# A change to a kernel

A Trainium2 kernel in Tile. Each change is traced through the code before it is run; then its result is given, and at the end why.

## The inputs

From the reference program:

~~~python
D_MODEL = 1024
BATCH = 1
SEQ = 1024
DEPTH = 2
CHUNK = 64
Q_BLOCK = 128
N_MIXERS = 2
N_A = (DEPTH + 1) // 2
N_B = DEPTH // 2
MLA_HEADS = 8
MLA_NOPE = 128
MLA_ROPE = 64
MLA_V = 128
MLA_Q_RANK = 384
MLA_KV_RANK = 256
MLA_IN = MLA_Q_RANK + MLA_KV_RANK + MLA_ROPE
ROPE_THETA = 10000.0
DIFF_HEADS = 8
DIFF_HEAD_DIM = 64
DIFF_V = 2 * DIFF_HEAD_DIM
DIFF_IN = 3 * DIFF_HEADS * 2 * DIFF_HEAD_DIM
D_FF = -(-8 * D_MODEL // (3 * 256)) * 256
ALPHA = (2 * DEPTH) ** 0.25
BETA = (8 * DEPTH) ** -0.25
LN_EPS = 1e-5
RMS_EPS = 1e-6
NEG_BIG = -1e30
kernel_name = "hybrid_mla_diffattn_deepnorm_encoder"
_drawn_inputs = setup_inputs
def setup_inputs(seed: int = 0) -> dict:
    key = jax.random.key(seed)
    ks = jax.random.split(key, 24)
    n = jax.random.normal
    f = jnp.float32
    d = D_MODEL
    return {
        "x": n(ks[0], (BATCH, SEQ, d), f),
        "mla_w_in": n(ks[1], (N_A, d, MLA_IN), f) * d ** -0.5,
        "mla_g_q": 1.0 + 0.02 * n(ks[2], (N_A, MLA_Q_RANK), f),
        "mla_g_kv": 1.0 + 0.02 * n(ks[3], (N_A, MLA_KV_RANK), f),
        "mla_w_uq": n(ks[4], (N_A, MLA_Q_RANK, MLA_HEADS * (MLA_NOPE + MLA_ROPE)), f) * MLA_Q_RANK ** -0.5,
        "mla_w_ukv": n(ks[5], (N_A, MLA_KV_RANK, MLA_HEADS * (MLA_NOPE + MLA_V)), f) * MLA_KV_RANK ** -0.5,
        "mla_w_o": n(ks[6], (N_A, MLA_HEADS * MLA_V, d), f) * (MLA_HEADS * MLA_V) ** -0.5 * BETA,
        "diff_w_in": n(ks[7], (N_B, d, DIFF_IN), f) * d ** -0.5,
        "diff_lam_q1": 0.1 * n(ks[8], (N_B, DIFF_HEAD_DIM), f),
        "diff_lam_k1": 0.1 * n(ks[9], (N_B, DIFF_HEAD_DIM), f),
        "diff_lam_q2": 0.1 * n(ks[10], (N_B, DIFF_HEAD_DIM), f),
        "diff_lam_k2": 0.1 * n(ks[11], (N_B, DIFF_HEAD_DIM), f),
        "diff_g_sub": 1.0 + 0.02 * n(ks[12], (N_B, DIFF_V), f),
        "diff_w_o": n(ks[13], (N_B, DIFF_HEADS * DIFF_V, d), f) * (DIFF_HEADS * DIFF_V) ** -0.5 * BETA,
        "ln_mix_g": 1.0 + 0.02 * n(ks[14], (DEPTH, d), f),
        "ln_mix_b": 0.02 * n(ks[15], (DEPTH, d), f),
        "ffn_w_gu": n(ks[16], (DEPTH, d, 2 * D_FF), f) * d ** -0.5,
        "ffn_w_down": n(ks[17], (DEPTH, D_FF, d), f) * D_FF ** -0.5 * BETA,
        "ln_ffn_g": 1.0 + 0.02 * n(ks[18], (DEPTH, d), f),
        "ln_ffn_b": 0.02 * n(ks[19], (DEPTH, d), f),
    }
def setup_inputs(seed=0):
    import zlib
    import numpy as np
    out = dict(_drawn_inputs(seed))
    spreads = {}
    factors = {'mla_g_q': 8.0, 'mla_g_kv': 8.0, 'diff_lam_k1': 8.0, 'diff_lam_q2': 8.0, 'diff_g_sub': 8.0}
    for name, (base, spread) in spreads.items():
        noise = np.random.default_rng([zlib.crc32(name.encode()), seed]).standard_normal(out[name].shape)
        drawn = base * np.exp(spread * noise) if base else spread * noise
        out[name] = __import__('jax').numpy.asarray(drawn.astype(out[name].dtype))
    for name, factor in factors.items():
        out[name] = (out[name] * factor).astype(out[name].dtype)
    return out
~~~

## The kernel

This version passes the check below. Parts that the changes do not touch are left out, as marked.

~~~python
import itertools
import math
from contextlib import ExitStack
import concourse.bass as bass
import concourse.tile as tile
from concourse import mybir
from concourse._compat import with_exitstack
F32 = mybir.dt.float32
F32R = mybir.dt.float32r
AF = mybir.ActivationFunctionType
ALU = mybir.AluOpType
PSUM = bass.MemoryType.PSUM
DRAM = bass.MemoryType.DRAM
P = 128
S = 1024
D = 1024
NTB = S // P
KD = D // P
H = 8
# ... lines 20 to 26 left out
ALPHA = 4.0 ** 0.25
LN_EPS = 1e-5
RMS_EPS = 1e-6
MLA_SCALE = float(192.0 ** -0.5)
LAMBDA_INIT = 0.8 - 0.6 * math.exp(-0.3)
BIGF = 3.0e38
PS_BUFS = (4, 2, 2)
# ... lines 34 to 39 stand in the diff
    tc: tile.TileContext,
    x,
    xt_in,
    w_in_a,
    w_a1,
    w_a2,
# ... lines 46 to 53 stand in the diff
    lam_k2,
    g_sub,
    w_o_b,
    ln_mix_g,
    ln_mix_b,
    w_gu,
# ... lines 60 to 69 left out
):
    nc = tc.nc
    V, A, G, T = nc.vector, nc.scalar, nc.gpsimd, nc.tensor
# ... lines 73 to 79 left out
    wp = ctx.enter_context(tc.tile_pool(name="wp", bufs=3))
    big = ctx.enter_context(tc.tile_pool(name="big", bufs=5))
    ps, ps_bufs, ps_stack = None, None, None
    def banks(name, bufs):
# ... lines 84 to 87 left out
        ps = ps_stack.enter_context(tc.tile_pool(name=name, bufs=1, space=PSUM, reuse_waits="tile"))
    banks("ps0", PS_BUFS_A)
    dr = ctx.enter_context(tc.tile_pool(name="dr", bufs=1, space=DRAM))
# ... lines 91 to 94 left out
    def f32(t):
        return t.bitcast(F32)
    def big_tile(name, dt=F32R):
        return big.tile([P, 2, 1024], dt, tag="big", name=name)
    def ps_s(name):
        return ps.tile([P, 512], F32, tag="s", bufs=ps_bufs[0], name=name)
    def ps_m(name):
        return ps.tile([P, 512], F32, tag="m", bufs=ps_bufs[1], name=name)
    def ps_t(name):
# ... lines 104 to 108 left out
    def load_w(src, cols, name, hi=None, lo=None, eng=None, raw=None, ins=False):
        if raw is None:
            raw = wp.tile([P, 1024], F32, tag="wr", bufs=2, name=f"r_{name}")
        nc.sync.dma_start(raw[:, :cols], src)
        if hi is None:
            hi = wp.tile([P, 1024], F32R, tag="wh", name=f"h_{name}")
            lo = wp.tile([P, 1024], F32R, tag="wl", name=f"l_{name}")
        A.copy(hi[:, :cols], raw[:, :cols])
        j = (eng or G).tensor_tensor(lo[:, :cols], raw[:, :cols], f32(hi[:, :cols]), ALU.subtract)
        return (hi, j.ins) if ins else (hi, lo)
    def mm3(ps_out, pairs):
        n = len(pairs)
        for i, (lh, ll, rh, rl) in enumerate(pairs):
            T.matmul(ps_out, lh, rh, start=(i == 0), stop=False)
            T.matmul(ps_out, lh, rl, start=False, stop=False)
            T.matmul(ps_out, ll, rh, start=False, stop=(i == n - 1))
    def tr(ps_out, in_):
        T.transpose(ps_out, in_, ident)
# ... lines 127 to 130 left out
    def behind(i, j):
        tc.add_manual_dep(
            i, j.name,
            mybir.DependencyInfo(mybir.DependencyClass.NoSync, mybir.DependencyReason.DATA),
            reason="kept in program order",
        )
    def layer_norm(z, sums, junk, y, g, b, name, dst, n=1):
        nmu = small(f"nmu_{name}", 2)
        V.tensor_scalar(nmu[:, 0:1], sums[:, 0:1], sums[:, 1:2], -1.0 / (32 * D), ALU.add, ALU.mult)
        V.tensor_scalar(nmu[:, 1:2], sums[:, 0:1], sums[:, 1:2], -1.0 / D, ALU.add, ALU.mult)
        ssq = small(f"ssq_{name}", 2)
        squares = [
            A.activation(
                junk[i], z[:, i * 512:(i + 1) * 512], AF.Square,
                bias=nmu[:, 0:1], scale=1.0 / 32, accum_out=ssq[:, i:i + 1],
# ... lines 146 to 148 left out
        centred = V.scalar_tensor_tensor(y, z, nmu[:, 1:2], g, ALU.add, ALU.mult)
        ve = small(f"ve_{name}")
        V.tensor_scalar(ve, ssq[:, 0:1], ssq[:, 1:2], LN_EPS, ALU.add, ALU.add)
        rs = small(f"rs_{name}")
        scaled = G.tensor_tensor(rs, ve, mhalf[:, 0:1], ALU.pow)
        for i in range(n):
            c = slice(i * D // n, (i + 1) * D // n)
# ... lines 156 to 178 stand in the diff
        nb = 1 if n <= 512 else 2
        w = n // nb
        l = lp.tile([P, 1024], F32, tag="l", name=f"l_{name}")
        mx = BIGF
        for b in range(nb):
            s = ps_s(f"s_{name}_{b}")
            ks = slice(b * w, (b + 1) * w)
            for j, (lh, rh) in enumerate(q_pass):
                T.matmul(s[:, :w], lh, rh[:, ks], start=(j == 0), stop=(j == len(q_pass) - 1))
            bv = s_bias[:, 896 - P * i + b * w:896 - P * i + (b + 1) * w]
            m = small(f"mx_{name}_{b}")
            V.tensor_tensor_reduce(l[:, ks], s[:, :w], bv, -scale, mx, ALU.add, ALU.min, m)
            mx = m
        sm = small(f"sm_{name}")
        ends["exp"] = A.activation(l[:, :n], l[:, :n], AF.Exp, bias=mx, scale=-1.0, accum_out=sm).ins
# ... lines 194 to 196 left out
    def transpose_block(ptp, pts, l, i, name):
        qc = (i % 2) * P
        for jq in range(i // 4 + 1):
            nj = min(4, i + 1 - 4 * jq)
            pt = ps_t(f"pt_{name}_{jq}")
# ... lines 202 to 204 left out
            for jp in range(2 * jq, 2 * jq + (nj + 1) // 2):
                n = min(2, i + 1 - 2 * jp)
                if i % 2 == 0:
                    pts[jp] = tuple(
                        ptp.tile([P, 2, 256], F32R, tag=f"pt{c}", name=f"pt{c}_{name}_{jp}") for c in "hl"
                    )
                src = pt[:, (jp % 2) * 256:(jp % 2) * 256 + n * P].rearrange("p (j q) -> p j q", j=n)
# ... lines 212 to 214 left out
    def pv_group(pts, g, v_of, name):
        po = ps_o(f"o_{name}")
        nj = 2 * g + 2
        for j in range(nj):
            hi, lo = pts[j // 2]
            vh, vl = v_of(j)
            c = slice(P, 256) if j == nj - 1 else slice(0, 256)
            first, last = j == 0, j == nj - 1
            for a, b, st, sp_ in ((vh, hi, first, False), (vh, lo, False, False), (vl, hi, False, last)):
                T.matmul(po[:, c], a, b[:, j % 2, c], start=st, stop=sp_, skip_group_check=True)
        return po
    def attention(score, turn, mix, fill, la, hp):
        blocks = [(h, i) for h in range(H - 1) for i in range(NTB)] + [(H - 1, i) for i in LAST_ORDER]
        for fn in fill.get(-1, ()):
# ... lines 229 to 242 left out
    def out_proj(side, w_o, o_dram, x_src, x_dst, lng, lnb, xo):
        with tc.tile_pool(name="op0", bufs=2, side=side, reuse_waits="tile") as pool:
# ... lines 245 to 258 left out
                raw = wp.tile([P, 1024], F32, tag="wr", bufs=2, name=f"r_wo0_{h}")
# ... lines 260 to 302 left out
    class OutProj:
        HEADS = H - 2
        def __init__(self, side, w_dr, o_dram, o_here, x_src, x_dst, scale):
            self.st = ExitStack()
            self.pool = self.st.enter_context(tc.tile_pool(name="op1", bufs=2, side=side, reuse_waits="tile"))
# ... lines 308 to 350 left out
        def split(self, tb, hs, o):
            oh, ol = (t[:, hs] for t in self.oh[tb])
            A.activation(oh, o, AF.Copy, scale=self.scale)
            V.scalar_tensor_tensor(ol, o, self.scale, f32(oh), ALU.mult, ALU.subtract)
        def product(self, tb, nh, heads, stop):
            if (tb, nh) not in self.m:
                where = ps_t if (nh and tb not in LAST_ORDER[:2]) or (tb, heads[0]) == (LAST_ORDER[1], self.HEADS) else ps_m
# ... lines 358 to 384 left out
        def rest(self, lng, lnb, xo):
# ... lines 386 to 402 left out
    def raw_x(y, xo, tb, name):
        c = slice((tb % 4) * P, (tb % 4) * P + P)
        pvs = []
        for kh in range(2):
            pt = ps_s(f"xTp_{name}_{kh}")
            for k in range(4):
                tr(pt[:, k * P:(k + 1) * P], y[:, (4 * kh + k) * P:(4 * kh + k + 1) * P])
            pv = pt.rearrange("p (k t) -> p k t", k=4)
            pvs.append(pv)
            if tb >= 4:
                hi, lo = (t[:, :, c] for t in xo[kh, 0])
                A.copy(hi, pv)
                V.tensor_tensor(lo, pv, f32(hi), ALU.subtract)
                A.copy(xo["r", kh, 0][:, :, c], pv)
        if tb < 4:
            b11, b12, b21, b22 = (xo["r", k, t][:, :, c] for k in range(2) for t in range(2))
            V.tensor_tensor(b12, pvs[0], b11, ALU.subtract)
            A.copy(b22, pvs[1])
            V.tensor_tensor(b11, b22, pvs[0], ALU.subtract)
            V.tensor_tensor(b21, b21, pvs[1], ALU.subtract)
            V.tensor_tensor(b21, b21, b12, ALU.add)
    def new_x(pools, name):
        xo = {}
        for kh in range(2):
            xo[kh, 0] = [
                pools[0].tile([P, 4, 512], F32R, tag=f"x{p}{kh}", name=f"x{p}{kh}_{name}", bufs=1) for p in "hl"
            ]
        for tag, pool, keys in (("ra", pools[1], ((1, 0), (1, 1))), ("rb", pools[2], ((0, 0), (0, 1)))):
            for kh, th in keys:
                xo["r", kh, th] = pool.tile([P, 4, 512], F32, tag=tag, name=f"xr{kh}{th}_{name}", bufs=2)
        return xo
    def split(dst, src, eng):
        hi, lo = dst
# ... lines 436 to 441 stand in the diff
        where = wp if tag in ("wh", "wl") else pool
        t = where.tile([P, 2, 512], F32R, tag=tag, name=f"op_{name}", bufs=6 if pool is where else 3)
        turns["last"] = split((t[:, 0], t[:, 1]), src, eng)
        return t
    def swap(side):
        return "left" if side == "right" else "right"
    def ffn(side, xo, xst, pending, layer, x_src, x_dst, lng, lnb, next_x, spare=()):
        nm = f"f{layer}"
        h_dr = [dr.tile([7, P, 4, 512], F32, name=f"h_dr{layer}_{g}") for g in range(3)]
        xst[2].close()
        st = ExitStack()
# ... lines 453 to 458 stand in the diff
        pg_dr = dr.tile([npre // 2, P, 4, 512], F32, name=f"pg_dr{layer}")
        def p1g0(n):
            t, i = (tmp[n], 2) if n in tmp and n > 1 else (pg[n // 2], 2 * (n % 2))
            return t[:, i], t[:, i + 1]
        def product(o, w, x, first):
            for k in range(4):
                kc = slice(k * P, (k + 1) * P)
                for a, b in ((0, 0), (0, 1), (1, 0)):
                    T.matmul(
                        o, w[:, a, kc], x[b][:, k, :], start=(first and k == 0 and (a, b) == (0, 0)),
                        stop=(k == 3 and a == 1), skip_group_check=True,
                    )
        def load(n):
            if n in r or n >= NFF:
                return
            r[n] = big_tile(f"gr{layer}_{n}", F32).rearrange("p a (b c) -> p (a b) c", b=2)
            nc.sync.dma_start(r[n], w_gu[layer, order[n]])
# ... lines 476 to 478 left out
            t = wp.tile([P, 2, 512], F32, tag="wr", name=f"gp{layer}_{n}", bufs=2)
# ... lines 480 to 482 left out
        begun = set()
        def prepare(n, pr):
# ... lines 485 to 498 left out
                s3 = wp.tile([P, 2, 512], F32, tag="wr", name=f"s3_{layer}_{n}", bufs=2)[:, 0]
                V.tensor_tensor(s3, a22, a11, ALU.subtract)
            src, eng = {
# ... lines 502 to 555 left out
        def activations(n, u2, u3, p1, g0):
            j, kh = n // 2, n % 2
# ... lines 558 to 578 left out
        for n in range(4):
            load_pre(n, G if n < 2 else V)
# ... lines 581 to 585 left out
        gates(2)
        r11, r12, r21, r22 = (xo["r", k, t] for k, t in ((0, 0), (0, 1), (1, 0), (1, 1)))
        xs = {}
        for key, where in (("t2", pool), ("t1", pool), ("b22", pool), ("t3", pool), ("t4", pool4)):
            xs[key] = [
                where.tile([P, 4, 512], F32R, tag=f"{key}{p}", name=f"{key}{p}_{nm}") for p in "hl"
# ... lines 592 to 597 stand in the diff
        ahead = 4
        for k in range(4):
            part("t1", k, r12, V)
        load_pre(4, V)
        for k in range(4):
            part("b22", k, r22, V)
# ... lines 604 to 606 left out
        for u in stream[:2]:
            prepare(*u)
        for k in range(4):
            V.tensor_tensor(r22[:, k], r22[:, k], r12[:, k], ALU.subtract)
            part("t2", k, r22, V)
        for u in stream[2:ahead]:
            prepare(*u)
        for k in range(4):
            part("t3", k, r11, V)
        for k in range(4):
            part("t4", k, r21, V)
        for i, u in enumerate(stream):
# ... lines 619 to 626 stand in the diff
        st = ExitStack()
        pool = st.enter_context(tc.tile_pool(name=f"fd{layer}", bufs=1, side=side, reuse_waits="tile"))
        stx = ExitStack()
        poolh = stx.enter_context(tc.tile_pool(name=f"fh{layer}", bufs=2, side=swap(side), reuse_waits="tile"))
        poolx = stx.enter_context(tc.tile_pool(name=f"fx{layer}", bufs=1, side=swap(side), reuse_waits="tile"))
        z, sums = {}, {}
        lo_half, hi_half = slice(0, 512), slice(512, 1024)
        groups = ((0, 4), (4, 8), (8, 11))
        tags = ("wh", "o", "wl", "o")
        tt = {
            j: poolx.tile([P, 2, 512], F32, tag=f"tt{j}", name=f"tt{layer}_{j}")
            for j in (range(11) if swap(side) == "left" else reversed(range(11)))
        }
        chain, in_order, banks_read = [], [], []
        def load_down(dst, src):
            i = nc.sync.dma_start(dst, src).ins
# ... lines 643 to 654 left out
        def w_block(kh, cs, name):
            for gi, (j0, j1) in enumerate(groups):
                r = big_tile(f"rw{layer}_{name}_{gi}", F32).rearrange("p a (b c) -> p (a b) c", b=2)
                src = w_dn[layer, 11 * kh + j0:11 * kh + j1, :, cs].rearrange("f p c -> p f c")
# ... lines 659 to 661 left out
        def unit(src, name, eng=G, tags=tags):
# ... lines 663 to 706 left out
        def added(half, cs, o, tb, acc=None, scale=1.0):
# ... lines 708 to 712 left out
        def finish(tb, junk, y=None):
# ... lines 714 to 721 left out
        for tb in range(4):
            z[tb] = pool.tile([P, D], F32, tag="zd", name=f"z{layer}_{tb}", bufs=4)
        hs, ws = from_h(0, "1"), b11()
        with tc.high_priority(100):
            hs, ws = (itertools.chain([next(x) for _ in range(early)], x) for x in (hs, ws))
        x4, y4 = accumulators("x", "x"), accumulators("y", "y")
        whole(x4, hs, ws, True)
        for tb in range(4, 8):
# ... lines 730 to 733 left out
        hs = from_h(3, "5")
        hs = itertools.chain([next(hs)], hs)
        for tb in (4, 5, 6, 7, 0, 1, 2, 3):
# ... lines 737 to 764 left out
        new, rest, normed = None, [], []
        if next_x is None:
            hs, ws = [], []
            for h, w in zip(from_h(2, "4", late=True), t4()):
                hs.append(h)
                ws.append(w)
                for t in range(2):
                    step(y4[t], h, w, t, False, len(hs) == 11)
            stx.close()
            last(0)
            last(1)
            for t in range(2, 4):
                for j in range(11):
                    step(y4[t], hs[j], ws[j], t, False, j == 10)
                last(t)
        else:
            gb = big_tile(f"gb_{nm}", F32)
            for i, src in enumerate((lng, lnb)):
                nc.gpsimd.dma_start(gb[:, i], src.partition_broadcast(P))
            whole(y4, from_h(2, "4", ("o",)), t4(), False)
            stx.close()
# ... lines 786 to 792 stand in the diff
                y = yb[t // 2][:, t % 2]
                V.scalar_tensor_tensor(
                    y[:, lo_half], z[t][:, lo_half], 1.0, y4[t], ALU.mult, ALU.add, accum_out=sums[t][:, 0:1]
                )
                A.copy(y[:, hi_half], z[t][:, hi_half])
            for t in range(4):
                y = yb[t // 2][:, t % 2]
                normed.append(layer_norm(
# ... lines 801 to 812 stand in the diff
    lat2 = [big_tile("ck_hi"), krp.tile([P, 2, S], F32R, tag="cklo", name="ck_lo")]
    kr1, kr2 = lat2[0][:, 1], lat2[1][:, 1]
    def lat(p, k, t0, n):
        if k < 4:
            return lat4[p][t0 // 512][:, k, t0 % 512:t0 % 512 + n]
        return lat2[p][:, 0, t0:t0 + n]
    early = ast.enter_context(tc.tile_pool(name="a1e", bufs=1))
    ba, cos, sin = (early.tile([P, S], F32, tag=n, name=n) for n in ("ba", "cos", "sin"))
    with tc.tile_pool(name="a0", bufs=2, side="right") as pool:
        xs, win = {}, []
        def load_x(tb, k0=0, k1=KD):
# ... lines 824 to 833 left out
        def load_w_in(k, n=1):
            hi = pool.tile([P, 704], F32R, tag=f"wih{k}", name=f"wih{k}", bufs=1)
            lo = pool.tile([P, 704], F32R, tag=f"wil{k}", name=f"wil{k}", bufs=1)
            raw = pool.tile([P, 704], F32, tag="wraw", name=f"wraw{k}", bufs=5)
# ... lines 838 to 856 left out
        with tc.issue_after(third):
            kt = pool.tile([P, NTB, P], F32, tag="kt", name="kt", bufs=1)
# ... lines 859 to 861 left out
        def project(tbs):
            ms = [(ps_m(f"hq{tb}"), ps_t(f"hk{tb}")) for tb in tbs]
            for k in range(KD):
                kc = slice(k * P, (k + 1) * P)
                wh, wl = win[k]
# ... lines 867 to 904 left out
        done = []
# ... lines 906 to 913 left out
        for tb, cn in done:
# ... lines 915 to 920 left out
        t = wp.tile([P, 5, 64], F32, tag="wr", name="lv", bufs=2)
        for i, src in enumerate((lam_q1, lam_k1, lam_q2, lam_k2)):
# ... lines 923 to 930 left out
    with ast as st:
        pool = st.enter_context(tc.tile_pool(name="a1", bufs=2, reuse_waits="tile"))
        vp = st.enter_context(tc.tile_pool(name="a1v", bufs=12, side="right", reuse_waits="tile"))
        lp = st.enter_context(tc.tile_pool(name="a1l", bufs=4, side="right", reuse_waits="tile"))
        ptp = st.enter_context(tc.tile_pool(name="a1p", bufs=5, side="right", reuse_waits="tile"))
        for t, src in ((cos, c_cos), (sin, c_sin), (ba, c_bias_a)):
            nc.sync.dma_start(t, src)
        vt, qr, qn, kn, wts, lt, pts = {}, {}, {}, {}, {}, {}, {}
# ... lines 939 to 961 left out
        def values(pr, tb):
# ... lines 963 to 969 left out
            vh = vp.tile([P, 256], F32R, tag="vh", name=f"vh{pr}_{tb}")
            vl = vp.tile([P, 256], F32R, tag="vl", name=f"vl{pr}_{tb}")
# ... lines 972 to 974 left out
        def q_nope(h, hf):
            if hf == 0:
                wts["h", h] = load_w(w_a1[h], 640, f"wa1_{h}")
            wh, wl = wts["h", h]
# ... lines 979 to 982 left out
            qh = pool.tile([P, 512], F32R, tag="qh", name=f"qh{h}_{hf}", bufs=3)
            ql = pool.tile([P, 512], F32R, tag="ql", name=f"ql{h}_{hf}", bufs=3)
# ... lines 985 to 987 left out
        def k_nope(h, hf):
            wh, wl = wts["h", h]
            if hf == 0:
                kn[h] = tuple(pool.tile([P, S], F32R, tag=f"kn{p}", name=f"kn{p}_{h}") for p in range(2))
            kh, kl = kn[h]
            t0 = hf * 512
            hs = slice(t0, t0 + 512)
# ... lines 995 to 999 left out
        def score_a(h, i):
            hf, c = i // 4, slice((i % 4) * P, (i % 4) * P + P)
# ... lines 1002 to 1012 left out
        def mix_a(h, g):
            hc = slice((h % 2) * P, (h % 2) * P + P)
            po = pv_group(pts.pop((h, g)), g, lambda j: tuple(v[:, hc] for v in vt[h // 2, j]), f"a{h}_{g}")
            ob = vp.tile([P, 256], F32, tag="ob", name=f"ob{h}_{g}", bufs=2)
# ... lines 1017 to 1019 left out
        def at(slot, fn, *args):
            fill.setdefault(slot, []).append(lambda: fn(*args))
        for fn, args in ((q_rope, (0, 0)), (q_nope, (0, 0)), (k_nope, (0, 0))):
            at(-1, fn, *args)
        for slot, tbs in ((0, (0, 1)), (2, (2, 3)), (3, (4, 5)), (4, (6, 7))):
# ... lines 1025 to 1029 left out
        for h in range(1, H):
            b = 8 * (h - 1)
            if h % 2 == 0:
                at(b + 2, q_rope, h // 2, 0)
                for slot, tb in ((3, 0), (4, 1), (6, 2), (7, 3), (8, 4), (8, 5), (9, 6), (11, 7)):
                    at(b + slot, values, h // 2, tb)
                at(b + 7, q_rope, h // 2, 1)
            at(b + 1, q_nope, h, 0)
            at(b + 2, k_nope, h, 0)
            at(b + (6 if h < H - 1 else 4), q_nope, h, 1)
            at(b + (7 if h < H - 1 else 5), k_nope, h, 1)
        at(12, constants)
        attention(score_a, turn_a, mix_a, fill, 2, (0, 0))
    banks("ps2", PS_BUFS)
    def x_pools(name, side):
        stacks = [ExitStack() for _ in range(3)]
        pools = [
            x.enter_context(tc.tile_pool(name=f"{n}{name}", bufs=1, side=side, reuse_waits="tile"))
# ... lines 1048 to 1058 stand in the diff
        cs = slice(c * 512, c * 512 + 512)
# ... lines 1060 to 1134 stand in the diff
            (q2, ql), k = q_slot[h, i // 4], kt[h % 2]
            (l0, r0), (l1, r1) = [
                softmax_block(
                    lp,
                    [(t[:, m * 512:m * 512 + 512][:, c], k[:, m]) for t in (q2, ql)],
                    bb, i, float(2.0 ** -(h + 1)), f"b{h}_{i}_{m}",
                )
                for m in range(2)
            ]
            G.tensor_scalar(l1[:, :n], l1[:, :n], r1, nlam, ALU.mult, ALU.mult)
            V.scalar_tensor_tensor(l0[:, :n], l0[:, :n], r0, l1[:, :n], ALU.mult, ALU.add)
            lt[h, i] = l0
# ... lines 1147 to 1154 stand in the diff
        def last_rows(tb):
            return ob[:, :, tb * P:(tb + 1) * P]
        def norm_b(h, g0=0, g1=4):
            t = lp.tile([P, S], F32, tag="l", name=f"sq{h}_{g0}")
            sqs[h, g0] = [(t[:, (g - g0) * 256:min(g + 2, g1) * 256 - g0 * 256],
                           o_rows(h, g, min(2, g1 - g))) for g in range(g0, g1, 2)]
            for sq, o in sqs[h, g0]:
                A.activation(sq, o, AF.Square)
        def norm_b2(h, g0=0, g1=4):
            parts = []
            for i, (sq, o) in enumerate(sqs.pop((h, g0))):
                m = ps_s(f"ms{h}_{g0}_{i}")[:, :sq.shape[1]]
                T.matmul(m, ones, sq, start=True, stop=True)
                parts.append((sq, o, m))
            for r, _, m in parts:
                A.activation(r, m, AF.Ln, bias=eps_rms, scale=1.0)
            for r, o, _ in parts:
                A.activation(r, r, AF.Exp, scale=-0.5)
                G.tensor_tensor(o, o, r, ALU.mult)
            if h < H - 2:
                for g in range(g0, g1):
                    nc.sync.dma_start(o_dr[1][g][h], o_rows(h, g))
        fill = {}
        def at(slot, fn, *args):
            fill.setdefault(slot, []).append(lambda: fn(*args))
# ... lines 1180 to 1209 stand in the diff
        at(8 * H - 6, norm_b, H - 1, 3, 4)
        at(8 * H - 5, norm_b2, H - 1, 3, 4)
        at(8 * H - 4, norm_b, H - 1, 2, 3)
        at(8 * H - 3, norm_b2, H - 1, 2, 3)
# ... lines 1214 to 1219 stand in the diff
        at(b, begin_out)
        for slot, what, args in (
            (3, "early", (first, (0, 1))), (4, "early", (first, (2, 3))), (5, "early", (first, (4, 5))),
            (8, "early", (second, tuple(range(H - 2)))), (9, "late", (first,)),
        ):
            at(b + slot, lambda what, *a: getattr(proj[0], what)(*a), what, *args)
# ... lines 1226 to 1228 left out
    xo, stacks = x_pools("m1", "left")
    pending = proj[0].rest(ln_mix_g[1], ln_mix_b[1], xo)
    banks("ps4", PS_BUFS)
    ffn("right", xo, stacks, pending, 1, xs_dr[2], out, ln_ffn_g[1], ln_ffn_b[1], None)
    ps_stack.close()
def kernel(**inputs):
    import numpy as np
    import concourse.bacc as bacc
    from concourse.bass_utils import run_bass_kernel_spmd
    a = {k: np.asarray(v) for k, v in inputs.items()}
    f = np.float32
    def cc(v):
        return np.ascontiguousarray(v)
    w_uq = a["mla_w_uq"][0].reshape(NQ, P, H, 192)
    w_ukv = a["mla_w_ukv"][0].reshape(NKV, P, H, 256)
    w_a1 = np.concatenate(
        [
            w_uq[..., :128].transpose(2, 1, 0, 3).reshape(H, P, NQ * P),
            w_ukv[..., :128].transpose(2, 1, 0, 3).reshape(H, P, NKV * P),
        ],
        axis=2,
    )
# ... lines 1251 to 1261 stand in the diff
    ang = np.arange(S, dtype=f)[:, None] * inv[None, :]
    cos, sin = np.cos(ang).astype(f), np.sin(ang).astype(f)
    c_cos = np.concatenate([cos.T] * 4, axis=0)
    c_sin = np.concatenate([sin.T, -sin.T] * 2, axis=0)
    c_krope = np.concatenate([cos, cos, -sin, sin], axis=1).reshape(NTB, P, P).transpose(1, 0, 2)
    p = np.arange(P)[:, None]
    c = np.arange(S)[None, :]
    masked = (p < 64) & (c >= 960)
    c_bias_a = np.where(masked, f(-1e30), f(0.0)).astype(f)
    c_bias_b = np.where(masked, f(-1e30), -np.abs(896 + p - c).astype(f)).astype(f)
    arrays = {
        "x": a["x"].reshape(S, D),
        "xt": cc(a["x"].reshape(NTB, P, KD, P).transpose(0, 3, 2, 1)).reshape(NTB, P, D),
        "w_in_a": a["mla_w_in"].reshape(KD, P, 704),
        "w_a1": w_a1,
        "w_a2": w_a2,
# ... lines 1278 to 1285 stand in the diff
        "lam_k2": a["diff_lam_k2"].reshape(64),
        "g_sub": a["diff_g_sub"].reshape(P, 1),
        "w_o_b": a["diff_w_o"].reshape(H, P, D),
        "ln_mix_g": a["ln_mix_g"],
        "ln_mix_b": a["ln_mix_b"],
        "w_gu": w_gu,
        "w_dn": a["ffn_w_down"].reshape(2, NFF, P, D),
        "ln_ffn_g": a["ln_ffn_g"],
        "ln_ffn_b": a["ln_ffn_b"],
        "c_ident": np.eye(P, dtype=f),
# ... lines 1296 to 1303 left out
    for name, v in arrays.items():
        v = cc(v)
        dram[f"in_{name}"] = v
        args.append(nc.dram_tensor(f"in_{name}", v.shape, mybir.dt.from_np(v.dtype), kind="ExternalInput").ap())
    args.append(nc.dram_tensor("out_0_dram", (S, D), F32, kind="ExternalOutput").ap())
# ... lines 1309 to 1312 left out
~~~

## The check

Each version is built for the chip and then run in the instruction-level simulator with its race detector on. The run must end, and the outputs must be finite and agree with the reference within bounds. A version can fail by a data race, a semaphore race, a deadlock, NaN or inf, wrong values, a read of memory that it has not written, or a refusal by the build. The simulator fills memory that was never written with NaN and refuses most reads of bytes that still belong to an earlier tile. Tile gives a tile its slot at its first write; tiles of one tag take their slots in the order in which the code first writes them, while other ready work may be reordered; a deadlock over slots is found when the kernel is built.

## Change 1, to the kernel above

~~~diff
--- before.py
+++ after.py
@@ -34,6 +34,9 @@
 PS_BUFS_A = (2, 3, 3)
 PS_BUFS_B = (3, 2, 2, 1)
 LAST_ORDER = (6, 7, 4, 5, 2, 3, 0, 1)
+UNITS = tuple(u for pr in range(H // 2) for u in (("qk", 2 * pr), ("v", pr), ("qk", 2 * pr + 1)))
+NU = len(UNITS)
+PER = 3
 @with_exitstack
 def trunk(
     ctx: ExitStack,
@@ -46,8 +49,8 @@
     g_q,
     g_kv,
     w_o_a,
-    w_b_qk,
-    w_b_v,
+    w_b,
+    w_b_raw,
     lam_q1,
     lam_k1,
     lam_q2,
@@ -156,23 +159,6 @@
             V.scalar_tensor_tensor(y[:, c], y[:, c], rs, b[:, c], ALU.mult, ALU.add)
             nc.sync.dma_start(dst[:, c], y[:, c])
         return squares[0].ins, centred.ins, scaled.ins
-    def to_xT(y, xT, tb, name, where):
-        hf, c = tb // 4, (tb % 4) * P
-        for kq in range(0, KD, 4):
-            pt = where[kq // 4](f"xTp_{name}_{kq}")
-            for k in range(4):
-                tr(pt[:, k * P:(k + 1) * P], y[:, (kq + k) * P:(kq + k + 1) * P])
-            pv = pt.rearrange("p (k t) -> p k t", k=4)
-            hi = xT[0][hf][:, kq:kq + 4, c:c + P]
-            lo = xT[1][hf][:, kq:kq + 4, c:c + P]
-            A.copy(hi, pv)
-            V.tensor_tensor(lo, pv, f32(hi), ALU.subtract)
-    def new_xT(pool, name):
-        t = {
-            (p, hf): pool.tile([P, KD, 512], F32R, tag=f"xT{p}{hf}", name=f"xT{p}{hf}_{name}")
-            for hf in range(2) for p in range(2)
-        }
-        return [[t[p, hf] for hf in range(2)] for p in range(2)]
     ends = {}
     def softmax_block(lp, q_pass, s_bias, i, scale, name):
         n = (i + 1) * P
@@ -436,6 +422,7 @@
         A.copy(hi, src)
         return eng.tensor_tensor(lo, src, f32(hi), ALU.subtract).ins
     turns = {"op": 0}
+    aside = []
     def op_unit(src, eng, name, tags=("wh", "wl"), pool=None):
         tag = tags[turns["op"] % len(tags)]
         turns["op"] += 1
@@ -453,6 +440,7 @@
         pool = st.enter_context(tc.tile_pool(name=f"ff{layer}", bufs=1, side=side, reuse_waits="tile"))
         pool4 = st.enter_context(tc.tile_pool(name=f"ft{layer}", bufs=1, side=swap(side), reuse_waits="tile"))
         pool_a = xst[3]
+        aside.append(pool4)
         order = [j + 11 * i for j in range(NFF // 2) for i in range(2)]
         npre = 6
         r, tmp, ops, acc, hp, pg = {}, {}, {}, {}, {}, {}
@@ -592,6 +580,7 @@
             ]
         def part(key, k, src, eng):
             split([t[:, k] for t in xs[key]], src[:, k], eng)
+        all_spare, spare = spare, list(spare)
         stream = [(n, pr) for n in range(2) for pr in "53"]
         for n in range(NFF):
             stream += [(n, pr) for pr in ("674" if n < 2 else "67543" if n < npre else "1627543")]
@@ -619,8 +608,8 @@
             if i + ahead < len(stream):
                 prepare(*stream[i + ahead])
             consume(*u)
-            if i % 5 == 0 and 40 <= i < 40 + 5 * len(spare):
-                spare[i // 5 - 8]()
+            while spare and (len(all_spare) - len(spare) + 1) * 120 <= (i - 16) * len(all_spare):
+                spare.pop(0)()
         st.close()
         for i in (1, 0):
             xst[i].close()
@@ -786,7 +775,7 @@
             new = next_x()
             with tc.high_priority(60):
                 for t in range(4, 8):
-                    to_xT(z[t], new, t, f"{nm}_{t}", (ps_s, ps_s))
+                    raw_x(z[t], new, t, f"{nm}_{t}")
             yb = [big_tile(f"y_{nm}_{i}", F32) for i in range(2)]
             junk = wp.tile([P, 2, 512], F32, tag="wr", name=f"junk_{nm}", bufs=2)
             for t in range(4):
@@ -801,12 +790,16 @@
                     y, sums[t], [junk[:, 0], junk[:, 1]], y, gb[:, 0], gb[:, 1], f"{nm}_{t}",
                     x_dst[t * P:(t + 1) * P, :],
                 ))
-                rest.append(lambda t=t, y=y: to_xT(y, new, t, f"{nm}_{t}", (ps_t, ps_s)))
+                rest.append(lambda t=t, y=y: raw_x(y, new, t, f"{nm}_{t}"))
         st.close()
         return new, rest, normed
     o_dr = [[dr.tile([H, P, 256], F32, name=f"o_dr{l}_{g}") for g in range(4)] for l in range(2)]
     wo_dr = [dr.tile([P, 2, D], F32, name=f"wo_dr{h}") for h in range(H)]
     xs_dr = [dr.tile([S, D], F32, name=f"xs_dr{l}") for l in range(3)]
+    ws_dr = [dr.tile([4, P, 4, P], F32, name=f"ws_dr{u}") for u in range(NU)]
+    x_dr = {p: dr.tile([P, 4, 2, 512], F32, name=f"x_dr{p}") for p in "1267453"}
+    p1_dr = [dr.tile([P, 512], F32, name=f"p1_dr{u}") for u in range(PER, 2 * PER)]
+    qk_dr = [[dr.tile([P, S], F32, name=f"qk_dr{h}_{i}") for i in range(2)] for h in range(H)]
     lat4 = [[big_tile(f"c{p}{hf}").rearrange("p a (b t) -> p (a b) t", b=2) for hf in range(2)] for p in range(2)]
     ast = ExitStack()
     krp = ast.enter_context(tc.tile_pool(name="krp", bufs=1))
@@ -1048,11 +1041,16 @@
             for x, n in zip(stacks, ("xo", "xa", "xb"))
         ]
         return new_x(pools, name), stacks + [pools[1]]
-    xst, wts = ExitStack(), {}
+    xst, rst, xop = ExitStack(), ExitStack(), []
     def next_x():
         pool = xst.enter_context(tc.tile_pool(name="xp0", bufs=1, side="right", reuse_waits="tile"))
-        wts["v", 0] = [load_w(w_b_v[0, kh], 1024, f"wbv0_{kh}") for kh in range(2)]
-        return new_xT(pool, "f0")
+        xop.extend(pool.tile([P, 4, 2, 512], F32R, tag=f"xop{i}", name=f"xop{i}") for i in range(2))
+        pool = rst.enter_context(tc.tile_pool(name="xr0", bufs=1, side="right", reuse_waits="tile"))
+        new = {(kh, 0): [xop[kh][:, :, p] for p in range(2)] for kh in range(2)}
+        for kh in range(2):
+            for th in range(2):
+                new["r", kh, th] = pool.tile([P, 4, 512], F32, tag=f"r{kh}{th}", name=f"xb{kh}{th}")
+        return new
     xo, stacks = x_pools("m0", "right")
     pending = out_proj("left", w_o_a, o_dr[0], x, xs_dr[0], ln_mix_g[0], ln_mix_b[0], xo)
     def split_wo(h, c):
@@ -1060,75 +1058,127 @@
         raw = wp.tile([P, 1024], F32, tag="wr", name=f"pwo{h}_{c}", bufs=2)[:, :512]
         nc.sync.dma_start(raw, w_o_b[h][:, cs])
         nc.sync.dma_start(wo_dr[h][:, :, cs], f32(op_unit(raw, V, f"pwo{h}_{c}")))
-    xT, rest, normed = ffn(
+    def combine(u, k):
+        t = aside[-1].tile([P, 4, P], F32, tag="ws", name=f"ws{u}_{k}", bufs=2)
+        nc.sync.dma_start(t, w_b_raw[u, k])
+        G.tensor_tensor(t[:, 3], t[:, 2], t[:, 3], ALU.add)
+        G.tensor_tensor(t[:, 2], t[:, 0], t[:, 2], ALU.subtract)
+        G.tensor_tensor(t[:, 0], t[:, 3], t[:, 0], ALU.subtract)
+        G.tensor_tensor(t[:, 1], t[:, 1], t[:, 0], ALU.subtract)
+        nc.sync.dma_start(ws_dr[u][k], t)
+    xo, rest, normed = ffn(
         "left", xo, stacks, pending, 0, xs_dr[0], xs_dr[1], ln_ffn_g[0], ln_ffn_b[0], next_x,
-        [lambda h=h, c=c: split_wo(h, c) for h in range(H) for c in range(2)],
+        [fn for u in range(NU) for fn in (
+            *(lambda u=u, k=k: combine(u, k) for k in range(4)),
+            *(lambda i=i: split_wo(i // 2, i % 2) for i in range(u * 2 * H // NU, (u + 1) * 2 * H // NU)),
+        )],
     )
     banks("ps3", PS_BUFS_B)
     with ExitStack() as st:
-        lp = st.enter_context(tc.tile_pool(name="b1l", bufs=5, reuse_waits="tile"))
         pool = st.enter_context(tc.tile_pool(name="b1", bufs=2, reuse_waits="tile"))
-        ptp = st.enter_context(tc.tile_pool(name="b1p", bufs=4, reuse_waits="tile"))
+        ws_st = ExitStack()
+        ws = ws_st.enter_context(tc.tile_pool(name="w0", bufs=1, reuse_waits="tile"))
         bb = pool.tile([P, S], F32, tag="bb", name="bb", bufs=1)
         nc.sync.dma_start(bb, c_bias_b)
         vt, lt, pts, sqs, q_slot = {}, {}, {}, {}, {}
-        qt = [big_tile(f"bq{j}") for j in range(2)]
-        kt = [big_tile(f"bk{j}") for j in range(2)]
-        ob = big_tile("bo", F32)
-        q_hi = [qt[0][:, 0], qt[0][:, 1], qt[1][:, 0]]
-        q_lo = [qt[1][:, 1]] + [pool.tile([P, S], F32R, tag=f"ql{j}", name=f"ql{j}", bufs=1) for j in range(2)]
-        for ql in q_lo:
-            for mp in range(2):
-                b = slice(64 - mp * 64, 128 - mp * 64)
-                z = bb[b, :512]
-                i = G.tensor_tensor(ql[b, mp * 512:mp * 512 + 512], z, z, ALU.subtract).ins
-                behind(i, normed[-1][2])
-        def values_b(pr, tb):
-            if ("v", pr) not in wts:
-                wts["v", pr] = [load_w(w_b_v[pr, kh], 1024, f"wbv{pr}_{kh}") for kh in range(2)]
-            w = wts["v", pr]
-            hf, c = tb // 4, slice((tb % 4) * P, (tb % 4) * P + P)
-            m = ps_m(f"bv{pr}_{tb}")
-            mm3(m[:, :256], [
-                (xT[0][hf][:, k, c], xT[1][hf][:, k, c],
-                 w[k // 4][0][:, (k % 4) * 256:(k % 4) * 256 + 256],
-                 w[k // 4][1][:, (k % 4) * 256:(k % 4) * 256 + 256])
-                for k in range(KD)
-            ])
-            vh = pool.tile([P, 256], F32R, tag="vh", name=f"bvh{pr}_{tb}", bufs=10)
-            vl = pool.tile([P, 256], F32R, tag="vl", name=f"bvl{pr}_{tb}", bufs=10)
-            i = A.copy(vh, m[:, :256])
-            j = V.tensor_tensor(vl, m[:, :256], f32(vh), ALU.subtract)
-            vt[pr, tb] = (vh, vl)
-            return i.ins, j.ins
-        def proj_b(h, which, hf):
-            if (which, h) not in wts:
-                wts[which, h] = load_w(w_b_qk[h, which], 1024, f"wb{h}_{which}")
-            wh, wl = wts[which, h]
+        ql_t = [pool.tile([P, S], F32R, tag=f"ql{j}", name=f"ql{j}", bufs=1) for j in range(2)]
+        done, src_t, low, wops, slots = set(), {}, {}, {}, {"n": 0}
+        def out_of(u, c, t, tile):
+            kind, i = UNITS[u]
+            if kind == "qk":
+                nc.sync.dma_start(qk_dr[i][c][:, (1 - t) * 512:(2 - t) * 512], tile)
+                return
+            h = 2 * i + c
+            m = ps_m(f"vT{h}_{t}")
+            for j in range(4):
+                tr(m[:, j * P:(j + 1) * P], tile[:, j * P:(j + 1) * P])
+            v = pool.tile([P, 2, 512], F32R, tag="v", name=f"v{h}_{t}", bufs=5)
+            split((v[:, 0], v[:, 1]), m, V)
+            vt[h, 1 - t] = v
+        def w_op(u, p):
+            raw = ws.tile([P, 4, P], F32, tag="rw", name=f"rw{u}_{p}", bufs=3)
+            if p in "124":
+                src = w_b[u, :, {"1": 0, "2": 1, "4": 3}[p]].rearrange("p (k c) -> p k c", k=4)
+            else:
+                src = ws_dr[u][:, :, {"6": 0, "3": 1, "7": 2, "5": 3}[p]].rearrange("k p c -> p k c")
+            nc.sync.dma_start(raw, src)
+            wops[u, p] = op_unit(raw.rearrange("p k c -> p (k c)"), G, f"b{u}_{p}")
+        def stage(tag, u):
+            return ws.tile([P, 512], F32, tag=tag, name=f"{tag}_{u}", bufs={"s0": slots["s0"], "s2": 3, "ct": 2}[tag])
+        def multiply(u, p):
+            w, x = wops.pop((u, p)), xop[src_t[p]]
+            m = ps_m(f"bp{u}_{p}")
+            for k in range(4):
+                kc = slice(k * P, (k + 1) * P)
+                for a, b in ((0, 0), (0, 1), (1, 0)):
+                    T.matmul(m, w[:, a, kc], x[:, k, b, :], start=(k == 0 and a == b), stop=(k == 3 and a == 1))
+            if p == "1":
+                low[u, 0] = stage("s0", u)
+                A.copy(low[u, 0], m)
+                if u >= PER and u < 2 * PER:
+                    nc.sync.dma_start(p1_dr[u - PER], low[u, 0])
+                return
+            if p == "6" and PER <= u < 2 * PER:
+                low[u, 0] = stage("s0", u)
+                nc.sync.dma_start(low[u, 0], p1_dr[u - PER])
+            s0 = low[u, 0]
+            if p == "2":
+                c = stage("ct", u)
+                V.tensor_tensor(c, s0, m, ALU.add)
+                out_of(u, 0, 0, c)
+            elif p == "6":
+                V.tensor_tensor(s0, s0, m, ALU.add)
+            elif p == "7":
+                low[u, 2] = stage("s2", u)
+                V.tensor_tensor(low[u, 2], s0, m, ALU.add)
+            elif p == "4":
+                c = stage("ct", u)
+                V.tensor_tensor(c, low[u, 2], m, ALU.add)
+                out_of(u, 1, 0, c)
+            elif p == "5":
+                V.tensor_tensor(low[u, 2], low[u, 2], m, ALU.add)
+                V.tensor_tensor(s0, s0, m, ALU.add)
+                out_of(u, 1, 1, low.pop((u, 2)))
+            else:
+                V.tensor_tensor(s0, s0, m, ALU.add)
+                out_of(u, 0, 1, low.pop((u, 0)))
+        def place(p):
+            src_t[p] = slots["n"] % 2
+            slots["n"] += 1
+            return xop[src_t[p]]
+        def fetch(p):
+            x = place(p).bitcast(F32)
+            for k in range(4):
+                nc.sync.dma_start(x[:, k], x_dr[p][:, k])
+        def form(p):
+            x = place(p)
+            for k in range(4):
+                if p == "6":
+                    t = ws.tile([P, 512], F32, tag="tt", name=f"t2_{k}", bufs=1)
+                    V.tensor_tensor(t, xo["r", 1, 1][:, k], xo["r", 0, 1][:, k], ALU.subtract)
+                else:
+                    t = xo["r", *{"7": (0, 0), "4": (1, 0), "5": (0, 1), "3": (1, 1)}[p]][:, k]
+                split((x[:, k, 0], x[:, k, 1]), t, V)
+                nc.sync.dma_start(x_dr[p][:, k], f32(x[:, k]))
+        def fetch_qk(h, which, hf):
+            raw = wp.tile([P, 2, 512], F32, tag="wr", name=f"rq{h}_{which}_{hf}", bufs=2)
             hs = slice(hf * 512, hf * 512 + 512)
-            m = ps_m(f"bp{h}_{which}_{hf}")
-            mm3(m, [(wh[:, k * P:k * P + P], wl[:, k * P:k * P + P], xT[0][hf][:, k, :], xT[1][hf][:, k, :])
-                    for k in range(KD)])
-            sc = float(2.0 ** (h + 1) / 8.0)
+            src = qk_dr[h][which].rearrange("(m p) t -> p m t", m=2)[:, :, hs]
+            for a in (slice(0, 64), slice(64, 128)):
+                nc.sync.dma_start(raw[a], src)
             if which == 0:
+                sc = float(2.0 ** (h + 1) / 8.0)
                 j = 2 * h + (hf if h < H - 1 else 1 - hf)
                 q2, ql = q_slot[h, hf] = q_hi[j % 3], q_lo[j % 3]
-                for mp in range(2):
-                    a = slice(mp * 64, mp * 64 + 64)
-                    b = slice(64 - mp * 64, 128 - mp * 64)
-                    qh = q2[:, mp * 512:mp * 512 + 512]
-                    A.activation(qh[a], m[a, :], AF.Copy, scale=sc)
-                    V.scalar_tensor_tensor(
-                        ql[a, mp * 512:mp * 512 + 512], m[a, :], sc, f32(qh[a]), ALU.mult, ALU.subtract
-                    )
-                    nc.gpsimd.dma_start(qh[b], qh[a])
+                A.activation(q2, raw.rearrange("p m t -> p (m t)"), AF.Copy, scale=sc)
+                a = slice(0, 64)
+                V.scalar_tensor_tensor(
+                    ql[a], raw[a].rearrange("p m t -> p (m t)"), sc, f32(q2[a]), ALU.mult, ALU.subtract
+                )
             else:
-                for mp in range(2):
-                    a = slice(mp * 64, mp * 64 + 64)
-                    b = slice(64 - mp * 64, 128 - mp * 64)
-                    k = kt[h % 2][:, mp]
-                    A.copy(k[a, hs], m[a, :])
-                    V.tensor_tensor(k[b, hs], m[a, :], f32(k[a, hs]), ALU.subtract)
+                k, b = kt[h % 2][:, :, hs], slice(64, 128)
+                A.copy(k, raw)
+                G.tensor_tensor(k[b], raw[b], f32(k[b]), ALU.subtract)
         def score_b(h, i):
             c = slice((i % 4) * P, (i % 4) * P + P)
             n = (i + 1) * P
@@ -1147,8 +1197,10 @@
         def turn_b(h, i):
             transpose_block(ptp, pts.setdefault((h, i // 2), {}), lt.pop((h, i)), i, f"b{h}_{i}")
         def mix_b(h, g):
-            hc = slice((h % 2) * P, (h % 2) * P + P)
-            po = pv_group(pts.pop((h, g)), g, lambda j: tuple(v[:, hc] for v in vt[h // 2, j]), f"b{h}_{g}")
+            po = pv_group(
+                pts.pop((h, g)), g,
+                lambda j: tuple(vt[h, j // 4][:, p, (j % 4) * P:(j % 4) * P + P] for p in range(2)), f"b{h}_{g}",
+            )
             V.tensor_copy(o_rows(h, g), po[:, :256])
         def o_rows(h, g, n=1):
             return ob[:, h % 2, g * 256:(g + n) * 256]
@@ -1180,30 +1232,72 @@
         def table():
             tc.keep_in_program_order(A.add_instruction(mybir.InstLoadActFuncSet(
                 name=nc.get_next_instruction_name(), act_func_set_id=6, engine=mybir.EngineType.Activation)))
-        def first_values():
-            for tb in range(4, 8):
-                out_of_banks = values_b(0, tb)
-                if tb < 7:
-                    for i, j in zip(normed[tb - 3], out_of_banks):
-                        behind(i, j)
-        at(-1, first_values)
-        at(-1, rest[0])
-        at(-1, proj_b, 0, 0, 1)
-        for tb in range(4):
-            for fn in rest[tb + 1:tb + 2]:
-                at(-1, fn)
-            at(-1, values_b, 0, tb)
-        at(-1, proj_b, 0, 0, 0)
-        at(-1, proj_b, 0, 1, 0)
-        at(-1, proj_b, 0, 1, 1)
+        order = "1267453"
+        done = [(u, p) for p in "12" for u in range(2 * PER)] + [(u, p) for p in order[2:] for u in range(PER)]
+        later = [(u, p) for p in order[2:] for u in range(PER, 2 * PER)]
+        for g in range(2, NU // PER):
+            later += [(u, p) for p in order for u in range(g * PER, (g + 1) * PER)]
+        stream = done + later
+        slots["s0"] = 2 * PER
+        begun = {"w": 0, "u": 0}
+        ahead = 3
+        def advance(n=1):
+            for _ in range(n):
+                i = begun["u"]
+                while begun["w"] < min(len(stream), i + ahead + 1):
+                    w_op(*stream[begun["w"]])
+                    begun["w"] += 1
+                u, p = stream[i]
+                if i >= len(done) and (i == len(done) or stream[i - 1][1] != p):
+                    j = i + PER
+                    if i == len(done):
+                        fetch(p)
+                    if j < len(stream):
+                        fetch(stream[j][1])
+                multiply(u, p)
+                begun["u"] += 1
+        src_t["1"], src_t["2"], slots["n"] = 0, 1, 2
+        advance(3)
+        rest[0]()
+        advance(2)
+        rest[1]()
+        advance(2)
+        rest[2]()
+        advance(2)
+        rest[3]()
+        for p in "12":
+            for k in range(4):
+                nc.sync.dma_start(x_dr[p][:, k], f32(xop[src_t[p]][:, k]))
+        advance(3)
+        for p in order[2:]:
+            form(p)
+            advance(PER)
+        ws_st.close()
+        rst.close()
+        qt = [big_tile(f"bq{j}") for j in range(2)]
+        kt = [big_tile(f"bk{j}").rearrange("p a t -> p a t") for j in range(2)]
+        ob = big_tile("bo", F32)
+        q_hi = [qt[0][:, 0], qt[0][:, 1], qt[1][:, 0]]
+        q_lo = [qt[1][:, 1]] + ql_t
+        for ql in q_lo:
+            z = bb[64:128]
+            G.tensor_tensor(ql[64:128], z, z, ALU.subtract)
+        lp = st.enter_context(tc.tile_pool(name="b1l", bufs=5, reuse_waits="tile"))
+        ptp = st.enter_context(tc.tile_pool(name="b1p", bufs=4, reuse_waits="tile"))
+        ws_st = ExitStack()
+        ws = ws_st.enter_context(tc.tile_pool(name="w1", bufs=1, reuse_waits="tile"))
+        slots["s0"] = 3
+        at(-1, advance, 3)
+        for which, hf in ((0, 0), (1, 0), (0, 1), (1, 1)):
+            at(-1, fetch_qk, 0, which, hf)
         at(-1, table)
+        n, left = 8 * (H - 2) - 3, len(later) - 3
+        for s_ in range(n):
+            at(s_, advance, (s_ + 1) * left // n - s_ * left // n)
         for h in range(1, H):
             b = 8 * (h - 1)
             for j, slot in enumerate((2, 3, 5, 6) if h < H - 1 else (1, 2, 3, 5)):
-                at(b + slot, proj_b, h, j // 2, j % 2 if h < H - 1 else 1 - j % 2)
-            if h % 2 == 0:
-                for slot, tb in ((1, 0), (3, 1), (6, 2), (7, 3), (8, 4), (9, 5), (10, 6), (13, 7)):
-                    at(b + slot, values_b, h // 2, tb)
+                at(b + slot, fetch_qk, h, j % 2, j // 2 if h < H - 1 else 1 - j // 2)
         for h in range(H - 1):
             at(8 * h + 9, norm_b, h)
             at(8 * h + 10, norm_b2, h)
@@ -1214,6 +1308,7 @@
         first, second = LAST_ORDER[:2]
         proj = []
         def begin_out():
+            ws_st.close()
             xst.close()
             proj.append(OutProj("right", wo_dr, o_dr[1], last_rows, xs_dr[1], xs_dr[2], gs))
         b = 8 * (H - 1) - 2
@@ -1251,11 +1346,14 @@
     rope = w_uq[..., 128:].reshape(NQ, P, H // 2, 128).transpose(2, 1, 0, 3).reshape(H // 2, P, NQ * P)
     uv = w_ukv[..., 128:].reshape(NKV, P, H // 2, 256).transpose(2, 1, 0, 3).reshape(H // 2, P, NKV * 256)
     w_a2 = np.concatenate([rope, uv], axis=2)
-    wd = a["diff_w_in"][0].reshape(KD, P, 3, H, 128)
-    w_b_qk = cc(wd[:, :, :2].transpose(3, 2, 1, 0, 4)).reshape(H, 2, P, KD * P)
-    w_b_v = (
-        wd[:, :, 2].reshape(2, 4, P, H // 2, 256).transpose(3, 0, 2, 1, 4).reshape(H // 2, 2, P, 1024)
-    )
+    wd = a["diff_w_in"][0].reshape(2, 4, P, 3, H, P)
+    w_u = np.stack([
+        np.stack([wd[:, :, :, 0, i], wd[:, :, :, 1, i]] if kind == "qk"
+                 else [wd[:, :, :, 2, 2 * i], wd[:, :, :, 2, 2 * i + 1]])
+        for kind, i in UNITS
+    ])
+    w_b = cc(w_u.transpose(0, 4, 1, 2, 3, 5)).reshape(NU, P, 4, 512)
+    w_b_raw = cc(w_u.transpose(0, 3, 4, 1, 2, 5)).reshape(NU, 4, P, 4, P)
     gu = a["ffn_w_gu"].reshape(2, 2, 4, P, 2, NFF, P)
     w_gu = gu.transpose(0, 5, 3, 4, 1, 2, 6).reshape(2, NFF, P, 4, 512)
     inv = (f(10000.0) ** (-np.arange(0, ROPE, 2, dtype=f) / f(ROPE))).astype(f)
@@ -1278,8 +1376,8 @@
         "g_q": a["mla_g_q"].reshape(RQ),
         "g_kv": a["mla_g_kv"].reshape(RKV),
         "w_o_a": a["mla_w_o"].reshape(H, P, D),
-        "w_b_qk": w_b_qk,
-        "w_b_v": w_b_v,
+        "w_b": w_b,
+        "w_b_raw": w_b_raw,
         "lam_q1": a["diff_lam_q1"].reshape(64),
         "lam_k1": a["diff_lam_k1"].reshape(64),
         "lam_q2": a["diff_lam_q2"].reshape(64),
~~~

### Trace

1. The diff, hunk by hunk.
 - Constants: `UNITS` (12 entries), `NU = 12`, `PER = 3`. Arguments `w_b`, `w_b_raw` replace `w_b_qk`, `w_b_v`.
 - `to_xT`/`new_xT` are removed; `raw_x` is used in `ffn`.
 - `aside` holds `pool4`. The spare schedule is now proportional.
 - New DRAM tiles: `ws_dr`, `x_dr`, `p1_dr`, `qk_dr`.
 - `next_x` makes `xop` and four raw tiles in `xr0`.
 - `combine` uses tag `ws` (2 slots) and writes `ws_dr`.
 - The second mixer's projections become seven-product units. Tags are `rw` 3, `s0` 6 then 3, `s2` 3, `ct` 2, `tt` 1, `v` 5; PSUM tag is `m`.
 - `fetch_qk` reads `qk_dr`. `mix_b` reads the new `vt` keys.
 - The fill schedule is rewritten. `begin_out` closes `ws_st`.
 - Host: `w_b`, `w_b_raw` layouts.

2. Host layout. `wd` is (kh, k, p, 3, H, c). `w_u` is (u, c, kh, k, p, col). Both results have third or fourth index 2c+kh, so 0..3 are A11, A12, A21, A22. `w_op` takes 0, 1, 3 for "1", "2", "4", which matches.

3. `combine`: t3 = A21+A22 = S1, t2 = A11−A21 = S3, t0 = S1−A11 = S2, t1 = A12−S2 = S4. The map `{"6": 0, "3": 1, "7": 2, "5": 3}` agrees. All operands are in SBUF and each GpSimd core reads only its own partitions.

4. Do all spare calls run? The FFN stream has 4+6+20+112 = 142 entries and there are 48+16 = 64 spares. At i=141, (141−16)·64 = 8000 ≥ 64·120 = 7680. All have run before `st.close()`, so `ws_dr` is complete and `pool4` is still open.

5. `raw_x` with hi tokens X11, X21 and low tokens X12, X22. It leaves r01 = X12−X11, r11 = X22, r00 = X22−X12 and r10 = X21−X22+X12−X11. `form("6")` takes r11−r01 = T2, "7" r00, "4" r10 = X21−T2, "5" r01, "3" r11. The sign of the fourth product is absorbed, since `multiply` adds it. The rest of `multiply` gives C11 at "2", C21 at "4", C22 at "5" and C12 at "3". Algebra closes.

6. Which columns? `out_of` writes `(1 - t) * 512:(2 - t) * 512`. Hence `qk_dr[h][0][:, 512:]` is written by product "2", and `qk_dr[h][0][:, :512]` by product "3", the last of the seven. For K, the high half comes from "4" and the low half from "5".

7. `fetch_qk`. Rows are loaded twice, at partitions 0..63 and 64..127. `q2` is hi in both halves and `ql` is lo on 0..63. `ql[64:128]` is zeroed from `bb[64:128]`, which is finite. K is hi below and lo above. The two passes give hi·hi + hi·lo + lo·hi. Closes.

8. Stage lifetimes. `done` is 12 + 15 = 27 entries. The advances before `ws_st.close()` are 3+2+2+2+3+5·3 = 27. `s0` holds six units. For units 3..5 the value is saved to `p1_dr` and reloaded at "6". In the second pool three slots serve three units at a time. Closes.

9. `v` has 5 slots. Unit 1 makes four tiles and unit 4's "2" makes the fifth. Unit 4's "4" must wait for head 0's mixes. Is there a cycle? The waiting tile pins an `m` bank and stalls products. Head 0 needs only `s`, `t`, `o` banks, data already in `qk_dr[0]` and the `v` tiles that unit 1 made in `done`, so its work stays ready and may be reordered ahead. Unit 4's "3" waits similarly for head 1, which needs `qk_dr[1]`, also complete. No cycle appears from printed lines, although `attention` is left out.

10. When is each `qk_dr` half read relative to its write? `later` has 15 entries for units 3..5, then 21 for units 6..8 and 21 for units 9..11, 57 in all. `at(-1, advance, 3)` takes three. Then `n = 8 * (H - 2) - 3` = 45 and `left` = 54, so after slot s the entries traced are 3 + (s+1)·54//45.
 - Head 1: unit 2 was finished in `done`.
 - Head 2, first read at slot 10: 3 + 11·54//45 = 3+13 = 16. Unit 3's "3" is entry 13. Written first.
 - Head 3, slot 18: 3+22 = 25. Unit 5's last entry is 15. Written first.
 - Head 4, slot 26: 3 + 27·54//45 = 3+32 = 35. Unit 6's "3" is entry 15+18+1 = 34. Written first, by one.
 - Head 5, slot 34: 3+42 = 45. Unit 8's last is 36. Written first.
 - Head 6, slot 40+2 = 42: 43·54 = 2322, 2322//45 = 51, total 54. Unit 9's "3" is entry 15+21+18+1 = 55. Not yet traced.

11. Is the slot 42 read really of that half? For h=6, `enumerate((2, 3, 5, 6))` gives j=0 at slot 42, and `at(b + slot, fetch_qk, h, j % 2, j // 2 ...)` is `fetch_qk(6, 0, 0)`. It reads `qk_dr[6][0]` with `hs = slice(0, 512)`. `UNITS[9]` is ("qk", 6), and its c=0, t=1 output comes from `out_of(u, 0, 1, low.pop((u, 0)))` in the "3" branch alone. Advance at slot 43 brings the total to 3 + 44·54//45 = 55, one slot late.

12. Could order inside a slot rescue it? The advances are registered before the fetches, so slot 42's advance is already counted in the 54. The loop of `attention` is left out, but any loop visiting slots in ascending order traces entry 55 after this read. The other half of the tile was written by "2" at entries 40..42, so the tile exists and only its low half is blank.

13. Does dependency tracking help? Tracking follows traced order: the read has no earlier writer of those bytes, and the later write is made to wait for the read. The DMA therefore copies never-written DRAM into `raw`, and the `AF.Copy` and subtraction would carry it into `q2` and `ql`, hence into head 6's scores. This is ordered, so it is not a race.

14. The remaining fetches. Head 6's K low half (slot 43) comes from "5", entries 52..54, already traced. Head 7 begins at slot 49, after slot 44 ended the stream at 57. Only `fetch_qk(6, 0, 0)` is early.

15. Weighing. Slot timing in step 9 is a weaker concern, with no cycle shown. The read in step 10 is certain on every schedule, because it is fixed by trace order. The expected failure is a read of memory never written, which could also show itself as NaN since such memory is filled with it. The forecast names the read.

Verdict before the run: it reads memory that it has not written, or goes out of bounds (chance of passing: 5 in 100).

### Result

The version produced NaN or inf.

~~~text
NonfiniteError: qk_dr6_0_134 has 65536 nan elements, 100%
~~~

## Trying a fix

Step 10 found it: the message's `qk_dr6_0` is `qk_dr[6][0]`, and 65536 is P·512, the low half that unit 9's "3" writes. The repair must trace that write before `fetch_qk(6, 0, 0)`; joining the fetch to K's at `b + 3` leaves product pacing and K's deadline alone.

~~~diff
--- before.py
+++ after.py
@@ -1297,5 +1297,5 @@
         for h in range(1, H):
             b = 8 * (h - 1)
-            for j, slot in enumerate((2, 3, 5, 6) if h < H - 1 else (1, 2, 3, 5)):
+            for j, slot in enumerate((3, 3, 5, 6) if h < H - 1 else (1, 2, 3, 5)):
                 at(b + slot, fetch_qk, h, j % 2, j // 2 if h < H - 1 else 1 - j // 2)
         for h in range(H - 1):
~~~

At slot 43 the total is 3 + 44·54//45 = 55, so unit 9's "3" is traced in that slot; its advance was registered before the fetch. There is no spare entry, and left-out `attention` must call the list in order, as its printed loop for slot -1 does. Q now arrives in K's slot, so scores should not precede it. Both `wr` slots serve that pair. The remaining risk is a later fault in heads 6 and 7 or `OutProj`. Chance of passing: 85 in 100.

The patched version passed the check.

The run confirms that one slot's delay cures the fault; the patched version was not run on a chip. It also moves Q's first fetch for heads 1 to 5, which needed no move, and gives up the slot between it and K's. Head 6 has no spare entry, and head 4, whose first fetch is now at slot 27, has 36 against 34, so a slower pacing could expose them. Calling slot 43's list in order was a guess at left-out `attention`.

## Why change 1 failed

Dependencies follow the order of tracing: a read of a DRAM tile waits only for writers traced before it. Before the change the projections needed no such order across slots, since `proj_b` multiplied from the resident `xT` and wrote the query tiles in the same call. The change put `qk_dr` between product and fetch, and paced the two by separate slot lists. A chip would be harmed too: the load would take stale DRAM bytes into head 6's queries. Not run.

The trace in hindsight. Steps 10 and 11 decided it, and their counts hold. Step 15 allowed for the appearance as NaN.
One order is false. Step 9 says "unit 4's "2" makes the fifth"; `for p in "12" for u in range(2 * PER)` makes it the second `v` tile, after unit 1's "2". The total of five before unit 4's "4" stands, so the slot question is unchanged.
The build finished, which settles step 9's doubt about a slot cycle found while building.
Step 12 rested on the left-out loop of `attention`; the message agrees with ascending slots, and so does the pass of the patched version.

To carry over. When a projection is moved behind a DRAM buffer and spread evenly over slots, count for each head the stream entry of the last product that writes each half, and compare it with the entries traced by the slot of its first fetch, the last groups included.
